# A change to a kernel

A Trainium2 kernel in Tile. Each change is traced through the code before it is run; then its result is given, and at the end why.

## The inputs

From the reference program:

~~~python
D_MODEL = 1024
BATCH = 1
SEQ = 256
DEPTH = 2
DEC_BATCH = 1
DEC_SEQ = 512
PAST_LEN = 128
M_HEADS = 4
M_QK_DIM = 256
M_V_DIM = 256
M_CHUNK = 128
M_IN = 2 * M_HEADS * M_QK_DIM + 2 * M_HEADS * M_V_DIM + 4 * M_HEADS
A_HEADS = 16
A_KV_HEADS = 4
A_GROUP = A_HEADS // A_KV_HEADS
A_HEAD_DIM = 64
WINDOW = 128
A_BLOCK = 128
A_SPAN = A_BLOCK + 2 * WINDOW
A_IN = A_HEADS * A_HEAD_DIM + 2 * A_KV_HEADS * A_HEAD_DIM
NUM_BUCKETS = 32
MAX_DISTANCE = 128
D_FF = 2816
CONV_WIDTH = 3
EPS = 1e-6
N_MIXERS = 2
N_MLSTM_LAYERS = (DEPTH + 1) // 2
N_ATTN_LAYERS = DEPTH // 2
kernel_name = 'hybrid_mlstm_swa_convffn_encoder'
_drawn_inputs = setup_inputs
def setup_inputs(seed: int = 0) -> dict:
    key = jax.random.key(seed)
    ks = jax.random.split(key, 24)
    nrm = lambda k, shape, s: jax.random.normal(k, shape, jnp.float32) * s
    d = D_MODEL
    ig_bias = nrm(ks[6], (N_MLSTM_LAYERS, 2, 1, M_HEADS), 0.1)
    f_bias = 3.0 + 3.0 * jax.random.uniform(ks[7], (N_MLSTM_LAYERS, 2, 1, M_HEADS), jnp.float32)
    b_gate = jnp.concatenate([ig_bias, f_bias], axis=2).reshape(N_MLSTM_LAYERS, 4 * M_HEADS)
    return {
        'x_prompt': nrm(ks[0], (BATCH, SEQ, d), 1.0),
        'x_sample': nrm(ks[1], (DEC_BATCH, DEC_SEQ, d), 1.0),
        'c_prompt': nrm(ks[2], (BATCH, d), 1.0),
        'c_sample': nrm(ks[3], (DEC_BATCH, d), 1.0),
        'adaln_w': nrm(ks[4], (DEPTH, d, 6 * d), 0.5 * d ** -0.5),
        'adaln_b': nrm(ks[5], (DEPTH, 6 * d), 0.02),
        'norm_g': 1.0 + nrm(ks[8], (DEPTH, 2, d), 0.05),
        'mlstm_w_in': nrm(ks[9], (N_MLSTM_LAYERS, d, M_IN), d ** -0.5),
        'mlstm_b_gate': b_gate,
        'mlstm_head_g': 1.0 + nrm(ks[10], (N_MLSTM_LAYERS, M_HEADS, M_V_DIM), 0.05),
        'mlstm_w_out': nrm(ks[11], (N_MLSTM_LAYERS, M_HEADS * M_V_DIM, d), (M_HEADS * M_V_DIM) ** -0.5),
        'attn_w_in': nrm(ks[12], (N_ATTN_LAYERS, d, A_IN), d ** -0.5),
        'attn_sink': nrm(ks[13], (N_ATTN_LAYERS, A_HEADS), 0.5),
        'attn_w_out': nrm(ks[14], (N_ATTN_LAYERS, A_HEADS * A_HEAD_DIM, d), (A_HEADS * A_HEAD_DIM) ** -0.5),
        'rel_bias': nrm(ks[15], (NUM_BUCKETS, A_HEADS), 0.5),
        'ffn_w_up': nrm(ks[16], (DEPTH, d, 2 * D_FF), d ** -0.5),
        'ffn_conv_w': nrm(ks[17], (DEPTH, CONV_WIDTH, 2 * D_FF), CONV_WIDTH ** -0.5),
        'ffn_conv_b': nrm(ks[18], (DEPTH, 2 * D_FF), 0.02),
        'ffn_w_down': nrm(ks[19], (DEPTH, D_FF, d), D_FF ** -0.5),
        'final_g': 1.0 + nrm(ks[20], (d,), 0.05),
    }
def setup_inputs(seed=0):
    import zlib
    import numpy as np
    out = dict(_drawn_inputs(seed))
    spreads = {}
    factors = {'mlstm_head_g': 6.641, 'attn_sink': 40.988, 'rel_bias': 2.807, 'ffn_conv_b': 7.192}
    for name, (base, spread) in spreads.items():
        noise = np.random.default_rng([zlib.crc32(name.encode()), seed]).standard_normal(out[name].shape)
        drawn = base * np.exp(spread * noise) if base else spread * noise
        out[name] = __import__('jax').numpy.asarray(drawn.astype(out[name].dtype))
    for name, factor in factors.items():
        out[name] = (out[name] * factor).astype(out[name].dtype)
    return out
~~~

## The kernel

This version passes the check below. Parts that the changes do not touch are left out, as marked.

~~~python
from contextlib import ExitStack, contextmanager
import numpy as np
import concourse.bacc as bacc
import concourse.bass as bass
import concourse.tile as tile
from concourse import mybir
from concourse.bass_utils import run_bass_kernel_spmd
F32 = mybir.dt.float32
R = mybir.dt.float32r
AF = mybir.ActivationFunctionType
ALU = mybir.AluOpType
P = 128
D = 1024
KC = D // P
T = 768
SEQS = ((256, 768), (0, 256))
SAMPLE, PROMPT = (256, 768, 0), (0, 256, 1)
RANGES = ((256, 512, 0), (512, 768, 0), PROMPT)
H = T // 2
HALVES = ((0, H, None), (H, T, None))
GAP = 4
TG = T + GAP
DEPTH = 2
FF = 2816
FC = FF // P
NPART = FC // 2
EPS = 1e-6
LAG = 3
GROUP = 3
HELD = float("inf")
BIG = 1.0e30
WINDOW = 128
NG = 0
AB = NG + 32
CW = AB + 96
CB = CW + 264
HG = CB + 88
FG = HG + 8
SK = FG + 8
BG = SK + 16
CT = BG + 2
NCST = CT + 16
ID = 0
MF = ID + P
MB = MF + P
OH = MB + P
NKC = OH + 512
U_MIN = 0
U_MOUT = 16
U_AIN = 20
U_AOUT = 26
U_FFN = 30
N_UNITS = U_FFN + DEPTH * NPART * 3
PAIRED = (0, 4, 1, 5, 2, 6, 3, 7)
def col(t):
    return t + (GAP if t >= 256 else 0)
def pieces(c0, c1):
    return [(max(c0, s0), min(c1, s1), q) for q, (s0, s1) in enumerate(SEQS) if max(c0, s0) < min(c1, s1)]
class Norm:
    def __init__(self, net, xt, rng, apply, on_pe=2, last=False, adds=None):
        self.net, self.xt, self.rng, self.apply = net, xt, rng, apply
        self.adds = adds or net.nc.gpsimd
        self.n = rng[1] - rng[0]
        self.sums = []
        self.on_pe = on_pe
        self.last = last
    def x(self, c):
        return self.xt[c // 4][:, c % 4, self.rng[0] : self.rng[1]]
    def square(self, c):
        net = self.net
        sq = net.tmp([P, self.n])
        net.nc.scalar.activation(sq, self.x(c), AF.Square)
        self.sums.append(sq)
        if 2 <= len(self.sums) and self.count < KC - self.on_pe:
            acc = self.sums[0]
            self.adds.tensor_tensor(acc, acc, self.sums.pop(), ALU.add)
        self.count += 1
    count = 0
    def stages(self):
        net, nc = self.net, self.net.nc
        yield 0.0
        nb = self.n // P
        pm = net.pa()
        for b in range(nb):
            for i, sq in enumerate(self.sums):
                net.mm(pm[:, 2 * b : 2 * b + 2], sq[:, b * P : (b + 1) * P], net.inv, i == 0, i == len(self.sums) - 1)
        r = net.nt.tile([P, nb], F32, tag="nr", name=net.nm("nr"), bufs=3)
        mean = pm[:, : 2 * nb].rearrange("p (b s) -> p b s", s=2)[:, :, 0]
        if self.last:
            nc.scalar.activation(r, mean, AF.Copy, bias=EPS)
        else:
            nc.vector.tensor_scalar(r, mean, EPS, None, ALU.add)
        nc.gpsimd.tensor_tensor(r, r, net.mhalf[:, :nb], ALU.pow)
        yield 2.0
        pr = net.pa()[:, : self.n]
        for b in range(nb):
            net.mm(pr[:, b * P : (b + 1) * P], r[:, b : b + 1].to_broadcast([P, P]), net.ident, True, True)
        yield from self.apply(self.x, pr, self.rng)
    def run(self):
        for c in range(KC):
            self.square(c)
        for _ in self.stages():
            pass
class Net:
    def __init__(self, tc, ctx, io):
        self.tc, self.nc, self.io = tc, tc.nc, io
        pool = lambda n, **k: ctx.enter_context(tc.tile_pool(name=n, bufs=1, **k))
# ... lines 108 to 115 left out
        self.n = 0
        self.fill = iter(())
        self.pend = []
    def start(self, rng, gen):
        self.pend.append([next(gen), rng, gen])
    def tick(self, us):
        for p in list(self.pend):
            if p[0] is not HELD:
                p[0] -= us
            if p[0] <= 0:
                p[0] = next(p[2], None)
                if p[0] is None:
                    self.pend.remove(p)
    def advance(self, rng, until=None):
        for p in list(self.pend):
            while p[1] == rng and p[0] != until:
                p[0] = next(p[2], None)
                if p[0] is None:
                    self.pend.remove(p)
                if until is None:
                    break
    def take(self, rng):
        (p,) = [p for p in self.pend if p[1] == rng]
        self.pend.remove(p)
        return p[2]
    def ready(self, rng):
        for p in list(self.pend):
            if p[1][0] < rng[1] and rng[0] < p[1][1]:
                for _ in p[2]:
                    pass
                self.pend.remove(p)
    def nm(self, s):
        self.n += 1
        return f"{s}_{self.n}"
    @contextmanager
    def banks(self, fixed):
        with self.tc.tile_pool(name="ps", bufs=1, space=bass.MemoryType.PSUM) as self.pb:
            self.bank = [self.pb.tile([P, 512], F32, name=self.nm("ps")) for _ in range(4)] if fixed else None
            yield
    def ps(self):
        if self.bank is None:
            return self.pb.tile([P, 512], F32, tag="ps", name=self.nm("ps"), bufs=4)
        self.turn += 1
        return self.bank[self.turn % 4]
    def pa(self):
        return self.psp.tile([P, 512], F32, tag="pa", name=self.nm("pa"), bufs=4)
    def slab(self, shape, dt=F32):
        return self.big.tile(shape, dt, tag="slab", name=self.nm("slab"), bufs=6)
    def tmp(self, shape, dt=F32):
        return self.nt.tile(shape, dt, tag="nt", name=self.nm("nt"), bufs=8)
    def cst(self, col, n=1):
        return self.cstt[:, col : col + n]
    def mm(self, out, lhsT, rhs, start, stop):
        self.nc.tensor.matmul(out, lhsT, rhs, start=start, stop=stop)
    def fp_copy_split(self, hi, lo, src, scale=None):
        nc = self.nc
        if scale is None:
            nc.scalar.copy(hi, src)
            return nc.vector.tensor_tensor(lo, src, hi.bitcast(F32), ALU.subtract)
        else:
            nc.scalar.activation(hi, src, AF.Copy, scale=scale)
            return nc.vector.scalar_tensor_tensor(lo, src, scale, hi.bitcast(F32), ALU.mult, ALU.subtract)
    def raw(self, src):
        t = self.stg.tile([P, 1024], F32, tag="raw", name=self.nm("raw"), bufs=5)
        self.nc.sync.dma_start(t, src)
        return t
    def load(self, u, h):
        return self.raw(self.io["w"][u, :, h * 1024 : (h + 1) * 1024])
    def split(self, src):
        hi = self.stg.tile([P, 1024], R, tag="whi", name=self.nm("whi"), bufs=3)
        lo = self.stg.tile([P, 1024], R, tag="wlo", name=self.nm("wlo"), bufs=3)
        self.fp_copy_split(hi, lo, src)
        return hi, lo
    def halves(self, u):
        for h in range(2):
            yield h, self.split(self.load(u, h))
    def step(self, gen, n=1):
        for _ in range(n):
            next(gen, None)
    def gemmT(self, w, q, act=None):
        for o in self.gemmT_steps(w, q, act):
            pass
        self.tick((5.2, 2.6)[q])
        return o
    def gemmT_steps(self, w, q, act=None):
        s0, s1 = SEQS[q]
        wh, wl = (t.rearrange("p (k m) -> p k m", k=KC) for t in w)
        ps = self.ps()
        o = ps[:, : s1 - s0]
        for k in range(KC):
            if act is None:
                ah, al = self.hh[:, k, s0:s1], self.hl[:, k, s0:s1]
            else:
                ah, al = act(k, s0, s1)
            self.mm(o, wh[:, k], ah, k == 0, False)
            self.mm(o, wh[:, k], al, False, False)
            self.mm(o, wl[:, k], ah, False, k == KC - 1)
            yield o
    def window(self, items):
        bank = {}
        for rng in RANGES:
# ... lines 217 to 219 left out
            for i, (w, consume) in enumerate(items):
                if (i, q) not in bank:
                    bank[i, q] = self.pa() if q else self.ps()
                wh, wl = (t.rearrange("p (k m) -> p k m", k=KC) for t in w)
                o = bank[i, q][:, c0 - s0 : c1 - s0]
# ... lines 225 to 230 left out
                if c1 == s1:
                    consume(q, bank[i, q][:, : s1 - s0])
    def gemmN(self, u, evac):
        ws = []
        for _, (hi, lo) in self.halves(u):
            ws.append((hi.rearrange("p (k m) -> p k m", k=4), lo.rearrange("p (k m) -> p k m", k=4)))
        for t in range(T // P):
            ps = self.ps()
            o = ps[:, :256]
            for k in range(KC):
                wh, wl = ws[k // 4]
                ah, al = self.hh[:, k, t * P : (t + 1) * P], self.hl[:, k, t * P : (t + 1) * P]
                self.mm(o, ah, wh[:, k % 4], k == 0, False)
                self.mm(o, al, wh[:, k % 4], False, False)
                self.mm(o, ah, wl[:, k % 4], False, k == KC - 1)
            evac(t, o)
    def setup(self):
        nc, io, cp = self.nc, self.io, self.cp
        self.cstt = cp.tile([P, NCST], F32, name="cstt")
        nc.sync.dma_start(self.cstt, io["cst"])
        self.kct = cp.tile([P, 3 * P], F32, name="kct")
        nc.sync.dma_start(self.kct[:, :P], io["kc"][:, :P])
        self.ident = self.kct[:, ID : ID + P]
        self.ones = cp.tile([P, P], F32, name="ones")
        nc.vector.memset(self.ones, 1.0)
        self.inv = cp.tile([P, 2], F32, name="inv")
        nc.vector.memset(self.inv, 1.0 / D)
        self.mhalf = cp.tile([P, 8], F32, name="mhalf")
        nc.vector.memset(self.mhalf, -0.5)
        self.silc = cp.tile([P, KC, 32], F32, name="silc")
# ... lines 261 to 264 left out
        self.mod = [cp.tile([P, 48, 2], F32, name=f"mod{l}") for l in range(DEPTH)]
        self.gain = [[cp.tile([P, KC, 2], F32, name=f"gain{l}{i}") for i in range(2)] for l in range(DEPTH)]
        self.zh = self.hp.tile([P, 4, 4, H], R, name="zh")
        self.zl = self.hp.tile([P, 4, 4, H], R, name="zl")
        flat = lambda z: z.rearrange("p a b c -> p (a b c)").rearrange("p (k t) -> p k t", k=KC)
        self.hh, self.hl = flat(self.zh), flat(self.zl)
    def load_x(self, src, ranges=RANGES, xt=None):
        xt = xt or [self.slab([P, 4, T]) for _ in range(2)]
        for c0, c1, _ in ranges:
            for i in range(2):
                self.nc.sync.dma_start(xt[i][:, :, c0:c1], src[:, 4 * i : 4 * i + 4, c0:c1])
        return xt
    def save_x(self, xt, dst, rng):
        c0, c1, _ = rng
        for i in range(2):
            self.nc.sync.dma_start(dst[:, 4 * i : 4 * i + 4, c0:c1], xt[i][:, :, c0:c1])
    def adaln(self, l, th):
        nc = self.nc
        hold = None
        def fetch(i):
            nonlocal hold
            k, h = divmod(i, 2)
            c0 = th * 2048 + h * 1024
            src = self.io["adaln_w"][l, k * P : (k + 1) * P, c0 : c0 + 1024]
            if k < 2:
                return self.raw(src)
            z = (i - 4) % 3
            if z == 0:
                hold = self.slab([P, 3, 1024])
            nc.sync.dma_start(hold[:, z], src)
            return hold[:, z]
        ps = self.ps()
        for i in range(2 * KC):
            k, h = divmod(i, 2)
            cur = fetch(i)
            for g in range(2):
# ... lines 301 to 303 left out
                )
            if i < 2 * KC - 1 and h:
                yield
        sb = self.stg.tile([P, 2, 256], F32, tag="raw", name=self.nm("sb"), bufs=5)
        sb = [sb[:, z] for z in range(2)]
# ... lines 309 to 320 left out
        if th == 0:
            for s in range(2):
# ... lines 323 to 329 left out
                )
        yield
    def adaln_g(self, l, grp):
        nc = self.nc
# ... lines 334 to 336 left out
        part = fetch(0)
        yield
        ps = self.ps()
        for k in range(KC):
# ... lines 341 to 348 left out
            if k < KC - 1:
                yield
        sb = self.stg.tile([P, 2, P], F32, tag="raw", name=self.nm("sb"), bufs=5)
        nc.vector.tensor_copy(sb[:, 0], ps[:, :P])
# ... lines 353 to 362 left out
        if i is not None:
            for s in range(2):
# ... lines 365 to 367 left out
                )
        yield
    def adaln_v(self, l, pool):
        nc = self.nc
# ... lines 372 to 376 left out
        raw = fetch(*rows[0])
        yield
        for grp, k in rows:
            if k == 0:
                acc = pool.tile([P, 2, 1024], F32, tag="ada", name=self.nm("ada"), bufs=1)
# ... lines 382 to 384 left out
            for s in range(2):
                w = self.silc[:, k, s : s + 1]
                if k == 0:
                    nc.vector.tensor_scalar(acc[:, s], row, w, None, ALU.mult)
                else:
                    stt(acc[:, s], row, w, acc[:, s], ALU.mult, ALU.add)
            if k < KC - 1:
                yield
                continue
            ps = self.ps()
# ... lines 395 to 398 left out
            sb = self.stg.tile([P, 2, 256], F32, tag="raw", name=self.nm("sb"), bufs=5)
# ... lines 400 to 413 left out
            if i is not None:
                for s in range(2):
# ... lines 416 to 418 left out
                    )
            yield
    def modulated(self, l, i):
        nc = self.nc
        def apply(x, pr, rng):
            c0, c1, q = rng
            for c in range(KC):
                t = self.tmp([P, c1 - c0])
                sh = self.mod[l][:, 24 * i + c, q : q + 1]
                nc.vector.scalar_tensor_tensor(t, x(c), self.gain[l][i][:, c, q : q + 1], pr, ALU.mult, ALU.mult)
                hi, lo = self.hh[:, c, c0:c1], self.hl[:, c, c0:c1]
                nc.scalar.activation(hi, t, AF.Identity, bias=sh)
                nc.vector.scalar_tensor_tensor(lo, t, sh, hi.bitcast(F32), ALU.add, ALU.subtract)
            return ()
        return apply
    def scaled(self, x, pr, rng):
        for c in range(KC):
            self.nc.vector.tensor_tensor(x(c), x(c), pr, ALU.mult)
        return ()
    def modulate(self, xt, rng, l, i):
        c0, c1, q = rng
        for c in range(KC):
            x = xt[c // 4][:, c % 4, c0:c1]
            self.nc.vector.tensor_scalar(
                x, x, self.gain[l][i][:, c, q : q + 1], self.mod[l][:, 24 * i + c, q : q + 1], ALU.mult, ALU.add
            )
            self.fp_copy_split(self.hh[:, c, c0:c1], self.hl[:, c, c0:c1], x)
    def output(self, x, pr, rng):
# ... lines 447 to 449 left out
        for c in range(KC):
            if c in (2, 5, 7):
                nc.scalar.activation(x(c), x(c), AF.Copy, scale=self.cst(FG + c))
                nc.gpsimd.tensor_tensor(x(c), x(c), side, ALU.mult)
            else:
                nc.vector.scalar_tensor_tensor(x(c), x(c), self.cst(FG + c), pr, ALU.mult, ALU.mult)
            self.nc.sync.dma_start(self.io["y"][:, c, rng[0] : rng[1]], x(c))
            if c % 2:
                yield 1.3
    def resid(self, xt, o, l, gc, c, rng):
        c0, c1, q = rng
        x = xt[c // 4][:, c % 4, c0:c1]
        self.nc.vector.scalar_tensor_tensor(x, o, self.mod[l][:, gc + c, q : q + 1], x, ALU.mult, ALU.add)
    def out_proj(self, u0, act, xt, l, apply):
        def tiles():
            kept = []
            for u in range(4):
                for h, w in self.halves(u0 + u):
                    kept.append(w)
                    yield 0, 2 * u + h, w
            for c in (5, 6, 7):
                yield 1, c, kept[c]
            yield 1, 4, self.split(self.load(u0 + 2, 0))
            for u in range(2):
                for h, w in self.halves(u0 + u):
                    yield 1, 2 * u + h, w
        norms = [Norm(self, xt, half, apply, last=True, adds=self.nc.vector) for half in HALVES]
        self.turn = 1
        for i, (z, c, w) in enumerate(tiles()):
            if i in (KC, 2 * KC - 1):
                yield
            c0, c1, _ = HALVES[z]
            o = self.ps()[:, : c1 - c0]
# ... lines 483 to 489 left out
    def product(self, o, w, act, c0, c1):
        wh, wl = (t.rearrange("p (k m) -> p k m", k=KC) for t in w)
        for k in range(KC):
            if act is None:
                ah, al = self.hh[:, k, c0:c1], self.hl[:, k, c0:c1]
            else:
                ah, al = act(k, c0, c1)
            self.mm(o, wh[:, k], ah, k == 0, False)
            self.mm(o, wh[:, k], al, False, False)
            self.mm(o, wl[:, k], ah, False, k == KC - 1)
    def mlstm(self, pool, gw, xt):
        nc, io = self.nc, self.io
        T6 = T // P
        G = 36
        A = self.slab([P, 4, T])
        B = self.slab([P, 4, T])
# ... lines 506 to 508 left out
        def gates(q, o):
            s0, s1 = SEQS[q]
            nc.scalar.activation(gi[:, s0:s1], o[0:G], AF.Identity, bias=self.cstt[0:G, BG : BG + 1])
            nc.scalar.activation(gf[:, s0:s1], o[64 : 64 + G], AF.Identity, bias=self.cstt[0:G, BG + 1 : BG + 2])
        def keep(t, i, c):
            def evac(q, o):
                s0, s1 = SEQS[q]
                self.fp_copy_split(t[:, 0, c, s0:s1], t[:, 1, c, s0:s1], o, (1.0 / 16.0, None)[i])
            return evac
        qt0 = self.slab([P, 2, 2, T], R)
        ws = [(gw, gates)] + [(w, keep(qt0, 0, c)) for c, w in self.halves(U_MIN)]
        self.load_x(io["x"], RANGES[2:], xt)
        nc.sync.dma_start(self.kct[:, P:], io["kc"][:, P : 3 * P])
# ... lines 522 to 524 left out
        self.start(PROMPT, norm.stages())
        self.window(ws)
        nc.scalar.preload_act_table_set("natural_log_exp_and_others")
        nc.scalar.activation(ex, gf, AF.Abs)
        nc.scalar.activation(ex, ex, AF.Exp, scale=-1.0)
        nc.scalar.activation(ex, ex, AF.Ln, bias=self.ones[0:G, 0:1])
        nc.vector.tensor_scalar(lf, gf, 0.0, None, ALU.min)
        nc.vector.tensor_tensor(lf, lf, ex, ALU.subtract)
        scan = nc.vector.tensor_tensor_scan
# ... lines 534 to 542 left out
        md = self.dp.tile([G, T], F32, name="mrows")
        nc.sync.dma_start(md, M)
        aT = pool.tile([P, T6, G], F32, name="aT")
        eT = pool.tile([P, T6, G], F32, name="eT")
        def columns(src, dst):
            pt = self.pa()[:, : T6 * G]
            for t in range(T6):
                nc.tensor.transpose(pt[:, t * G : (t + 1) * G], src[:, t * P : (t + 1) * P], self.ident[0:G, 0:G])
            nc.vector.tensor_copy(dst, pt.rearrange("p (t g) -> p t g", g=G))
        hsT = [self.slab([P, 4, T]) for _ in range(2)]
        for h in range(4):
# ... lines 554 to 565 left out
            for i in range(2):
                if h == 0 and i == 0:
                    qk.append(qt0)
                    continue
                t = self.slab([P, 2, 2, T], R)
                for c, w in self.halves(U_MIN + 3 * h + i):
                    for q in range(2):
                        keep(t, i, c)(q, self.gemmT(w, q))
                        if h and (q <= c or h > 1):
                            self.step(self.fill)
                    if h:
                        self.step(self.fillp)
                qk.append(t)
            qt, kt = qk
            def values():
                v = self.slab([P, 2, T6, 258], R)
                nc.vector.memset(v[:, 0, :, 256:258].bitcast(F32), 1.0)
                nc.vector.memset(v[:, 1, :, 256:258].bitcast(F32), 0.0)
                def evac(t, o):
                    self.fp_copy_split(v[:, 0, t, :256], v[:, 1, t, :256], o)
                    if t % 2 == 0:
                        self.step(self.fill)
                    elif h:
                        self.step(self.fillp)
                self.gemmN(U_MIN + 3 * h + 2, evac)
                return v
            if h == 0:
                v = values()
                columns(a, aT)
            pts = {}
            for q, (s0, s1) in enumerate(SEQS):
                n = (s1 - s0) // P
                for j in range(n):
                    kj = s0 // P + j
                    ks = slice(kj * P, (kj + 1) * P)
                    S = self.pa()[:, : s1 - s0]
# ... lines 602 to 605 left out
                    w = (n + 1) * P
                    nb = (j + 1) * P
                    E = pool.tile([P, 640], F32, tag="E", name=self.nm("E"), bufs=2)
                    ab = aT[:, kj, 32 + h : 33 + h]
                    af = aT[:, kj, h : h + 1]
                    act = nc.scalar.activation
                    if j:
                        act(E[:, : j * P], mb[:, 1, s0 : s0 + j * P], AF.Exp, bias=ab, scale=-1.0)
                    act(E[:, j * P : nb], mb[:, 3, ks], AF.Exp, bias=ab, scale=-1.0)
                    act(E[:, nb : nb + P], mb[:, 2, ks], AF.Exp, bias=af, scale=-1.0)
                    if j < n - 1:
                        act(E[:, nb + P : w], mb[:, 0, (kj + 1) * P : s1], AF.Exp, bias=af, scale=-1.0)
                    nc.vector.tensor_tensor(E[:, :nb], S[:, :nb], E[:, :nb], ALU.mult)
                    nc.vector.tensor_tensor(E[:, nb:w], S[:, j * P :], E[:, nb:w], ALU.mult)
                    if q == 0:
                        t = [pool.tile([P, 640], R, tag="PT", name=self.nm("PT"), bufs=8) for _ in range(2)]
                        self.fp_copy_split(t[0][:, :w], t[1][:, :w], E[:, :w])
                        pts[q, j, 0] = [x[:, nb:w] for x in t]
                        pts[q, j, 1] = [x[:, :nb] for x in t]
                    else:
                        for d, cols in ((0, slice(nb, w)), (1, slice(0, nb))):
                            m = cols.stop - cols.start
                            pts[q, j, d] = [self.tmp([P, m], R) for _ in range(2)]
                            self.fp_copy_split(*pts[q, j, d], E[:, cols])
            if h:
                v = values()
            if h == 0:
                nc.vector.tensor_tensor(F, F, M, ALU.add)
                nc.scalar.activation(F, F, AF.Exp, scale=-1.0)
                columns(F, eT)
            ss = pool.tile([P, T6], F32, tag="ss", name=self.nm("ss"), bufs=2)
            for q, (s0, s1) in enumerate(SEQS):
# ... lines 638 to 640 left out
                for i in range(n):
                    ti = s0 // P + i
                    hs = pool.tile([P, 256], F32, tag="hs", name=self.nm("hs"), bufs=4)
                    hq.append(hs)
                    dn = pool.tile([P, 2], F32, tag="dn", name=self.nm("dn"), bufs=4)
                    out = []
                    for d in range(2):
                        o = self.pa()[:, :258]
                        js = range(0, i + 1) if d == 0 else range(i, n)
                        for j in js:
                            ph, pl = pts[q, j, d]
                            c0 = (i - j) * P if d == 0 else i * P
                            tj = s0 // P + j
                            self.mm(o, ph[:, c0 : c0 + P], v[:, 0, tj], j == js[0], False)
# ... lines 655 to 663 left out
                    sq = pool.tile([P, 256], F32, tag="sq", name=self.nm("sq"), bufs=1)
# ... lines 665 to 682 left out
        for u in range(4):
            for c, w in self.halves(U_MIN + 12 + u):
                ch = 2 * u + c
                for q, (s0, s1) in enumerate(SEQS):
                    o = self.gemmT(w, q)
                    self.step(self.fill)
                    sg = pool.tile([P, s1 - s0], F32, tag="E", name=self.nm("sg"), bufs=2)
                    nc.scalar.activation(sg, o, AF.Sigmoid)
# ... lines 691 to 693 left out
    def swa(self, pool):
        nc, io = self.nc, self.io
        oh = pool.tile([33, 512], F32, tag="t", name="oh", bufs=4)
        nc.sync.dma_start(oh, io["kc"][0:33, OH : OH + 512])
        rb = pool.tile([33, 16], F32, name="rb")
        nc.vector.memset(rb[32:33], 1.0)
        nc.sync.dma_start(rb[0:32], io["rel_bias"])
        def halves2(o, hh, ll, p0):
            src = o[p0 : p0 + 64]
            for b in (p0, 64 - p0):
                nc.scalar.copy(hh[b : b + 64], src)
            for b in (p0, 64 - p0):
                nc.vector.tensor_tensor(ll[b : b + 64], src, hh[p0 : p0 + 64].bitcast(F32), ALU.subtract)
        kk = [self.slab([P, 2, 2, T], R) for _ in range(2)]
        def keys(c):
            def evac(q, o):
                s0, s1 = SEQS[q]
                for e in range(2):
                    halves2(o, kk[c][:, e, 0, s0:s1], kk[c][:, e, 1, s0:s1], 64 * e)
            return evac
        qts = [None] * 4
        def queries(u, c):
            if c == 0:
                qts[u] = self.slab([P, 4, T], R)
            qt = qts[u]
            def evac(q, o):
                s0, s1 = SEQS[q]
                for e in range(2):
                    src = o[64 * e : 64 * e + 64]
                    hi = qt[64 * e : 64 * e + 64, 2 * c + e, s0:s1]
                    lo = qt[64 - 64 * e : 128 - 64 * e, 2 * c + e, s0:s1]
                    nc.scalar.activation(hi, src, AF.Copy, scale=0.125)
                    nc.vector.scalar_tensor_tensor(lo, src, 0.125, hi.bitcast(F32), ALU.mult, ALU.subtract)
            return evac
        items = [(w, keys(c)) for c, w in self.halves(U_AIN)]
        rest = self.halves(U_AIN + 2)
        items.append((next(rest)[1], queries(0, 0)))
        self.window(items)
        pb = self.pa()[0:16]
        self.mm(pb, rb, oh, True, True)
        bs = pool.tile([16, 512], F32, tag="t", name="bs", bufs=4)
        nc.scalar.copy(bs, pb)
        bd = self.dp.tile([16, 512], F32, name="brow")
        nc.sync.dma_start(bd, bs)
        v = pool.tile([P, T // P, 256], F32, name="vn")
        self.gemmN(U_AIN + 1, lambda t, o: nc.scalar.copy(v[:, t], o))
        _, w = next(rest)
        evac = queries(0, 1)
        for q in range(2):
            evac(q, self.gemmT(w, q))
        att = [self.slab([P, 4, T]) for _ in range(2)]
        def project(u):
            for c, w in self.halves(U_AIN + 2 + u):
                evac = queries(u, c)
                for q in range(2):
                    for o in self.gemmT_steps(w, q):
                        yield
                    evac(q, o)
        def pack(c):
            for s0, s1 in SEQS:
                self.fp_copy_split(self.hh[:, c, s0:s1], self.hl[:, c, s0:s1], att[c // 4][:, c % 4, s0:s1])
        class Block:
            pass
        blocks = []
        for j in range(8):
            for q, (s0, s1) in enumerate(SEQS):
                n = (s1 - s0) // P
                for i in range(n):
                    b = Block()
                    b.j, b.q, b.i, b.n, b.s0, b.s1 = j, q, i, n, s0, s1
                    b.lo = max(0, i - 1)
                    b.nk = min(n - 1, i + 1) - b.lo + 1
                    b.K = b.nk * P
                    blocks.append(b)
        bias = {}
        po = {}
        def scores(b):
            j, kv = b.j, b.j // 2
            if j not in bias:
                bias[j] = []
                for e in range(2):
                    bt = pool.tile([P, 384], F32, tag="bt", name=self.nm("bt"), bufs=3)
                    row = bd[2 * j + e : 2 * j + e + 1]
                    nc.sync.dma_start(
                        bt, bass.AP(tensor=row.tensor, offset=row.offset, ap=[[1, P], [1, 384]])
                    )
                    bias[j].append(bt)
            co = (b.lo - b.i + 1) * P
            k0 = b.s0 + b.lo * P
            q0 = b.s0 + b.i * P
            K = b.K
            b.t = t = pool.tile([P, 2, 384], F32, tag="t", name=self.nm("t"), bufs=4)
            st = pool.tile([P, 8], F32, tag="st", name=self.nm("st"), bufs=6)
            rm, mx, sm, rd = (st[:, 2 * z : 2 * z + 2] for z in range(4))
            for e in range(2):
                S = self.pa()[:, :K]
                qb = qts[j // 2][:, 2 * (j % 2) + e, q0 : q0 + P]
                for z in range(2):
                    self.mm(S, qb, kk[kv // 2][:, kv % 2, z, k0 : k0 + K], z == 0, z == 1)
                nc.vector.tensor_tensor_reduce(
                    out=t[:, e, :K], in0=S, in1=bias[j][e][:, 384 - co - K : 384 - co][:, ::-1], op0=ALU.add, op1=ALU.max,
                    scale=1.0, scalar=-BIG, accum_out=rm[:, e : e + 1],
                )
            sk = self.cst(SK + 2 * j, 2)
            nc.vector.tensor_tensor(mx, rm, sk, ALU.max)
            nc.vector.tensor_tensor(rd, sk, mx, ALU.subtract)
            nc.vector.tensor_scalar(mx, mx, -1.0, None, ALU.mult)
            for e in range(2):
                nc.scalar.activation(
                    t[:, e, :K], t[:, e, :K], AF.Exp, bias=mx[:, e : e + 1], accum_out=sm[:, e : e + 1]
                )
            nc.scalar.activation(rd, rd, AF.Exp)
            nc.vector.tensor_tensor(rd, rd, sm, ALU.add)
            nc.vector.reciprocal(rd, rd)
            for e in range(2):
                nc.gpsimd.tensor_scalar(t[:, e, :K], t[:, e, :K], rd[:, e : e + 1], 1.0, ALU.mult, ALU.mult)
        def flip(b):
            b.pt = pool.tile([P, 2, 384], F32, tag="pt", name=self.nm("pt"), bufs=5)
            for e in range(2):
                pp = self.pa()[:, : b.K]
                for kb in range(b.nk):
                    ks = slice(kb * P, (kb + 1) * P)
                    nc.tensor.transpose(pp[:, ks], b.t[:, e, ks], self.ident)
                if e:
                    nc.vector.tensor_copy(b.pt[:, e, : b.K], pp)
                else:
                    nc.scalar.copy(b.pt[:, e, : b.K], pp)
        def values(b):
            j, kv = b.j, b.j // 2
            if b.i == 0:
                po[j, b.q] = self.ps()
            o = po[j, b.q]
            for kb in range(b.nk):
                for e in range(2):
                    self.mm(
                        o[64 * e : 64 * e + 64, b.i * P : (b.i + 1) * P],
                        v[:, b.s0 // P + b.lo + kb, kv * 64 : (kv + 1) * 64],
                        b.pt[:, e, kb * P : (kb + 1) * P],
                        kb == 0,
                        kb == b.nk - 1,
                    )
            if b.i == b.n - 1:
                nc.scalar.copy(att[j // 4][:, j % 4, b.s0 : b.s1], o[:, : b.s1 - b.s0])
        fill = iter(())
        nb = len(blocks)
        packed = 0
        for x in range(nb + LAG + 1):
            if x < nb:
                if x % 12 == 0:
                    for _ in fill:
                        pass
                    u = x // 12 + 1
                    fill = project(u) if u < 4 else iter(())
                scores(blocks[x])
            for _ in range(3):
                next(fill, None)
            if LAG <= x < nb + LAG:
                flip(blocks[x - LAG])
            if x > LAG and (x - LAG) % GROUP == 0:
                for b in blocks[x - LAG - GROUP : x - LAG]:
                    values(b)
                if x >= 36 and b.i == b.n - 1 and b.q == 1:
                    while packed <= b.j:
                        pack(packed)
                        packed += 1
        return None
    B11, B21, T2, T3, T1, T4, B22 = range(7)
    def quarter(self, i):
        y = lambda z: z.rearrange("p j k t -> p (j k) t")
        if i < 2:
            return [[y(z)[:, 4 * i + k] for k in range(4)] for z in (self.yh, self.yl)]
        if i < 6:
            return [[y(z)[:, 4 * i - 8 + k] for k in range(4)] for z in (self.zh, self.zl)]
        return self.b22
    def combined(self, l, i, pool):
        nc = self.nc
        one = lambda dt: pool.tile([P, H], dt, tag="bq", name=self.nm("bq"), bufs=8)
        full = {}
        def put(j, k, src):
            hi, lo = self.quarter(j)
            return self.fp_copy_split(hi[k], lo[k], src)
        def modulate(b, c, x, pr, rng):
            c0, c1, _ = rng
            for p0, p1, q in pieces(c0, c1):
                s = slice(p0 - c0, p1 - c0)
                sh = self.mod[l][:, 24 * i + c, q : q + 1]
                nc.vector.scalar_tensor_tensor(
                    b[:, s], x(c)[:, s], self.gain[l][i][:, c, q : q + 1], pr[:, s], ALU.mult, ALU.mult
                )
                nc.scalar.activation(b[:, s], b[:, s], AF.Identity, bias=sh)
        def apply(x, pr, rng):
            if rng[0] == 0:
                for c in range(KC):
                    full[c] = one(F32)
                    modulate(full[c], c, x, pr, rng)
                    put((self.B11, self.B21)[c // 4], c % 4, full[c])
                return
            (_, _, q), = pieces(*rng[:2])
            held = self.slab([P, KC, H])
            stt = nc.vector.scalar_tensor_tensor
            sh = lambda c: self.mod[l][:, 24 * i + c, q : q + 1]
            dsh = pool.tile([P, 4], F32, name="dsh")
            nc.vector.tensor_tensor(
                dsh, self.mod[l][:, 24 * i + 4 : 24 * i + 8, q], self.mod[l][:, 24 * i : 24 * i + 4, q], ALU.subtract
            )
            def scale(c):
                stt(held[:, c], x(c), self.gain[l][i][:, c, q : q + 1], pr, ALU.mult, ALU.mult)
            late = []
            def put_late(j, k, src):
                hi, lo = self.quarter(j)
                nc.scalar.copy(hi[k], src)
                flush()
                late.append((lo[k], src, hi[k].bitcast(F32)))
            def flush():
                while late:
                    nc.vector.tensor_tensor(*late.pop(), ALU.subtract)
            for k in range(4):
                scale(k)
                stt(full[k], held[:, k], sh(k), full[k], ALU.add, ALU.subtract)
                put_late(self.T1, k, full[k])
                yield HELD
            scale(4)
            flush()
            for k in range(1, 4):
                scale(4 + k)
            yield HELD
            for k in range(4):
                stt(full[k], held[:, 4 + k], sh(4 + k), full[k], ALU.add, ALU.subtract)
                put_late(self.T2, k, full[k])
                yield HELD
            for k in range(4):
                nc.vector.tensor_tensor(full[4 + k], full[4 + k], full[k], ALU.subtract)
                put_late(self.T4, k, full[4 + k])
                yield HELD
            self.b22 = [[one(R) for _ in range(4)] for _ in range(2)]
            for k in range(4):
# ... lines 930 to 932 left out
                stt(lo, held[:, 4 + k], sh(4 + k), hi.bitcast(F32), ALU.add, ALU.subtract)
            yield HELD
            for k in range(4):
                stt(held[:, k], held[:, 4 + k], dsh[:, k : k + 1], held[:, k], ALU.add, ALU.subtract)
                put_late(self.T3, k, held[:, k])
                yield HELD
            flush()
            yield HELD
        return apply
    def quarters(self, o, w, j, start):
        hi, lo = self.quarter(j)
        wh, wl = (t.rearrange("p (k m) -> p k m", k=4) for t in w)
        mm = self.nc.tensor.matmul
        for k in range(4):
            mm(o, wh[:, k], hi[k], start=start and k == 0, stop=False, skip_group_check=True)
            mm(o, wh[:, k], lo[k], start=False, stop=False, skip_group_check=True)
            mm(o, wl[:, k], hi[k], start=False, stop=k == 3, skip_group_check=True)
        self.tick(2.1)
    def evict(self, r, o):
        for p0, p1, _ in pieces(0, H):
            self.nc.scalar.copy(r[:, col(p0) : col(p0) + p1 - p0], o[:, p0:p1])
    def outset(self, o, w, r1):
        part = lambda i: [t[:, 512 * i : 512 * (i + 1)] for t in w]
        self.quarters(o, part(0), self.B11, True)
        self.nc.scalar.copy(r1[:, col(H) :], o)
        yield
        self.quarters(o, part(1), self.B21, False)
        self.evict(r1, o)
    def pair(self, pool, u, bank, rows, rest=False):
# ... lines 962 to 966 left out
        tt(q[2], q[2], q[3], ALU.add)
        if not rest:
            wa = self.split(ra)
        tt(q[0], q[2], q[0], ALU.subtract)
        tt(q[1], q[1], q[0], ALU.subtract)
        s1h, s1l = (pool.tile([P, 512], R, tag=t, name=self.nm(t), bufs=1) for t in ("s1h", "s1l"))
        part = lambda w, i: [t[:, 512 * i : 512 * (i + 1)] for t in w]
        fork = r1[:, col(H) :]
        if not rest:
            fork = a = bank(0)
            self.quarters(a, part(wa, 0), self.B11, True)
# ... lines 978 to 984 left out
        def fifth():
            self.quarters(e, (s1h, s1l), self.T1, True)
            nc.scalar.copy(p5, e)
        if not rest:
            fifth()
        self.quarters(b, part(wc, 0), self.T2, False)
        d = bank(3)
        nc.scalar.copy(d, b)
        if rest:
            fifth()
        else:
            self.quarters(a, part(wa, 1), self.B21, False)
            self.evict(r1, a)
# ... lines 998 to 1005 left out
    def prepare(self, u0, l):
# ... lines 1007 to 1014 left out
        self.fp_copy_split(*wa, self.load(u0 + 1, 0))
        for i in range(0 if l else 2):
            self.fp_copy_split(*ahead[i], self.load(u0 + 3 + i, 0))
        return wa, ahead, spare
    def head(self, u0, last_tile, pool, urows, mark, early):
        nc = self.nc
        part = lambda w, i: [t[:, 512 * i : 512 * (i + 1)] for t in w]
        wa2, ahead, spare = early
        done = spare is None
        spare = spare or self.slab([P, 3072], R)
        s1 = [
            [pool.tile([P, 512], R, tag=t, name=self.nm(t), bufs=1) for t in ("s1h", "s1l")],
# ... lines 1027 to 1031 left out
        ra[1], rb[1] = (self.load(u0 + 1, h) for h in range(2))
        ah = [None if done else self.load(u0 + 3 + i, 0) for i in range(2)]
        q = [[t[:, 512 * i : 512 * (i + 1)] for t in ab for i in range(2)] for ab in zip(ra, rb)]
        wa, wc, wb = [None, wa2], [None] * 2, [None] * 2
# ... lines 1036 to 1039 left out
        def sums(i):
            tt = nc.vector.tensor_tensor
            s2, s4, s1_, a22 = q[i]
            tt(s1_, s1_, a22, ALU.add)
            nc.scalar.copy(s1[i][0], s1_)
            tt(s2, s1_, s2, ALU.subtract)
            tt(s4, s4, s2, ALU.subtract)
            tt(s1[i][1], s1_, s1[i][0].bitcast(F32), ALU.subtract)
            tt(s1_, a22, s2, ALU.subtract)
        def split(src, to=None):
            hi, lo = to or (self.stg.tile([P, 1024], R, tag=t, name=self.nm(t), bufs=3) for t in ("whi", "wlo"))
            nc.scalar.copy(hi, src)
            return (hi, lo), lambda: nc.vector.tensor_tensor(lo, src, hi.bitcast(F32), ALU.subtract)
# ... lines 1053 to 1057 left out
        for _ in last_tile:
            pass
        norm = self.take(HALVES[1])
        step = lambda n=1: [next(norm, None) for _ in range(n)]
        if not done:
            self.fp_copy_split(*ahead[0], ah[0])
        first = self.outset(fixed(0), wa[0], rows[0][0])
        next(first)
        step()
        sums(1)
        wc[1] = self.split(ra[1])
        next(first, None)
        step()
        pa = lambda: self.pa()[:, :H]
        second = self.outset(pa(), wa[1], rows[1][0])
        next(second)
        step()
        third = self.outset(pa(), ahead[0], urows[1][:, 0])
        next(third)
        step()
        if not done:
            self.fp_copy_split(*ahead[1], ah[1])
        next(second, None)
        step()
        next(third, None)
        fourth = self.outset(pa(), ahead[1], urows[1][:, 2])
        next(fourth)
        fork = lambda i: nc.scalar.copy(banks[i][1], rows[i][0][:, col(H) :])
        fork(0)
# ... lines 1087 to 1090 left out
        step()
        next(fourth, None)
        step()
        banks.append([pa() for _ in range(3)])
# ... lines 1095 to 1131 left out
    def ffn(self, l, xt, pool, last_tile, apply, keep=None):
        nc = self.nc
        u0 = U_FFN + l * NPART * 3
        early = self.prepare(u0, l)
        next(last_tile)
        urows = [self.slab([P, 4, TG]) for _ in range(2)]
        for urow in urows:
            nc.gpsimd.memset(urow[:, :, 256 : 256 + GAP], 0.0)
        behind = []
        def conv(u, y, ch):
            cb = self.cst(CB + l * 44 + ch)
            w = lambda tap: self.cst(CW + (l * 44 + ch) * 3 + tap)
            nc.scalar.activation(y, u, AF.Identity, bias=cb, scale=w(1))
            stt = nc.vector.scalar_tensor_tensor
            stt(y[:, 1:], u[:, :-1], w(0), y[:, 1:], ALU.mult, ALU.add)
            stt(y[:, :-1], u[:, 1:], w(2), y[:, :-1], ALU.mult, ALU.add)
        def up(p):
            urow = urows[0] if p == 0 else urows[1]
            fixed = lambda i: self.bank[i][:, :H]
            if p == 0:
                eng = mybir.EngineType
                self.ready(HALVES[0])
                with self.tc.manual_schedule(engines={eng.PE, eng.Activation, eng.DVE}):
                    behind[:] = self.head(u0, last_tile, pool, urows, mark, early)
            for i in range(2):
                if p:
                    rows = [urow[:, 2 * i + j] for j in range(2)]
                    with ExitStack() as order:
                        for ins in behind[2 * i :] if p == 1 else ():
                            order.enter_context(self.tc.issue_after(ins))
                        self.pair(pool, u0 + 3 * p + i, fixed, rows, rest=p == 1)
                if i == 0:
                    yrow = self.slab([P, 4, TG])
                    g = self.slab([P, 2, 2, TG], R)
                for j in range(2):
                    y = yrow[:, 2 * i + j]
                    conv(urow[:, 2 * i + j], y, i * FC + 2 * p + j)
                    if i == 0:
                        nc.scalar.activation(y, y, AF.Silu)
                    else:
                        nc.gpsimd.tensor_tensor(y, y, yrow[:, j], ALU.mult)
                        self.fp_copy_split(g[:, 0, j], g[:, 1, j], y)
            return g
        def mark(t):
            hi, _ = self.quarter(self.B11)
            self.mm(t, hi[0][:, :P], hi[0], True, True)
        def down(p, g):
            ws = (w for _, w in self.halves(u0 + 3 * p + 2))
            chunk = lambda w, i: [t[:, 512 * i : 512 * (i + 1)] for t in w]
            def tile(w, c, rng):
                s0, s1, _ = rng
                o = self.pa()[:, : s1 - s0]
                cs = slice(c % 4 * P, (c % 4 + 1) * P)
                for i in range(2):
                    wh, wl = chunk(w, i)
                    gh, gl = (g[:, z, i, col(s0) : col(s0) + s1 - s0] for z in range(2))
                    self.mm(o, wh[:, cs], gh, i == 0, False)
                    self.mm(o, wh[:, cs], gl, False, False)
                    self.mm(o, wl[:, cs], gh, False, i == 1)
                self.resid(xt, o, l, 40, c, rng)
            if p < NPART - 1:
                for h, w in enumerate(ws):
                    for rng in SAMPLE, PROMPT:
                        for c in range(4 * h, 4 * h + 4):
                            tile(w, c, rng)
                return
            ws = list(ws)
            for rng in RANGES:
                norm = Norm(self, xt, rng, apply, last=keep is None and rng is RANGES[-1], adds=None if keep is not None else nc.vector)
                for c in range(KC):
                    tile(ws[c // 4], c, rng)
                    norm.square(c)
                    if keep is not None or rng is not RANGES[-1] or c < 3:
# ... lines 1205 to 1215 left out
    def run(self):
        tc = self.tc
        self.setup()
        with self.banks(False), tc.tile_pool(name="mlstm", bufs=1) as pool:
            act = self.first(pool)
        xs = self.dp.tile([P, KC, T], F32, name="xs")
        for l in range(DEPTH):
            if l == 1:
                with self.banks(False), tc.tile_pool(name="swa", bufs=1) as pool:
                    act = self.swa(pool)
            with self.banks(True), tc.tile_pool(name="ffn", bufs=1) as pool:
                self.yh = pool.tile([P, 2, 4, H], R, name="yh")
                self.yl = pool.tile([P, 2, 4, H], R, name="yl")
# ... lines 1229 to 1250 left out
        def chain(*gens):
            for g in gens:
                yield from g
        self.fillp = chain(*(self.adaln_g(0, grp) for grp in range(2, 6)))
        self.fill = self.adaln_v(1, pool)
        act = self.mlstm(pool, gates, xt)
        for _ in chain(self.fillp, self.fill):
            pass
        return act
def _colpack(a):
    a = a.reshape(a.shape[:-1] + (-1, P))
    return np.moveaxis(a, -1, 0).reshape(P, -1)
def _unit_T(w):
    return w.reshape(KC, P, 2, P).transpose(1, 2, 0, 3).reshape(P, 2048)
def _unit_N(w):
    return w.reshape(KC, P, 256).transpose(1, 0, 2).reshape(P, 2048)
def _unit_D(w):
    return w.reshape(2, P, 2, 512).transpose(1, 2, 0, 3).reshape(P, 2048)
def _buckets():
    out = np.zeros(511, np.int64)
    edges = [8, 12, 16, 23, 32, 46, 64, 91]
    for i in range(511):
        rel = i - 255
        n = abs(rel)
        b = n if n < 8 else 7 + sum(n >= e for e in edges)
        out[i] = b + (16 if rel > 0 else 0)
    return out
def _shape_constants():
    kc = np.zeros((P, NKC), np.float32)
    kc[:, ID : ID + P] = np.eye(P, dtype=np.float32)
    s = np.arange(P)[:, None]
    t = np.arange(P)[None, :]
    kc[:, MF : MF + P] = np.where(s > t, BIG, 0.0)
    kc[:, MB : MB + P] = np.where(s < t, BIG, 0.0)
    b = _buckets()
    kc[b, OH + 510 - np.arange(511)] = 1.0
    rel = 255 - np.arange(511)
    kc[32, OH : OH + 511] = np.where(np.abs(rel) > WINDOW, -BIG, 0.0)
    return kc
# ... lines 1290 to 1341 left out
def build(arr):
    from contextlib import ExitStack
    nc = bacc.Bacc("TRN2", target_bir_lowering=False, num_devices=1, dynamic_dma_scratch_size=1024)
    io = {
        n: nc.dram_tensor(f"in_{n}_dram", a.shape, mybir.dt.from_np(a.dtype), kind="ExternalInput").ap()
        for n, a in arr.items()
    }
    io["y"] = nc.dram_tensor("out_0_dram", (P, KC, T), F32, kind="ExternalOutput").ap()
    with tile.TileContext(nc, schedule_with_timeline_sim=True) as tc, ExitStack() as ctx:
        Net(tc, ctx, io).run()
    return nc
def kernel(**inputs):
    arr = _pack({n: np.asarray(a) for n, a in inputs.items()})
    nc = build(arr)
    r = run_bass_kernel_spmd(nc, [{f"in_{n}_dram": a for n, a in arr.items()}], core_ids=[0])
    y = r.results[0]["out_0_dram"].transpose(1, 0, 2).reshape(D, T).T
    return (
        np.ascontiguousarray(y[0:256]).reshape(1, 256, D),
        np.ascontiguousarray(y[256:768]).reshape(1, 512, D),
    )
~~~

## The check

Each version is built for the chip and then run in the instruction-level simulator with its race detector on. The run must end, and the outputs must be finite and agree with the reference within bounds. A version can fail by a data race, a semaphore race, a deadlock, NaN or inf, wrong values, a read of memory that it has not written, or a refusal by the build. The simulator fills memory that was never written with NaN and refuses most reads of bytes that still belong to an earlier tile. Tile gives a tile its slot at its first write; tiles of one tag take their slots in the order in which the code first writes them, while other ready work may be reordered; a deadlock over slots is found when the kernel is built.

## Change 1, to the kernel above

~~~diff
--- before.py
+++ after.py
@@ -27,6 +27,7 @@
 EPS = 1e-6
 LAG = 3
 GROUP = 3
+AHEAD = 6
 HELD = float("inf")
 BIG = 1.0e30
 WINDOW = 128
@@ -737,14 +738,18 @@
         nc.sync.dma_start(bd, bs)
         v = pool.tile([P, T // P, 256], F32, name="vn")
         self.gemmN(U_AIN + 1, lambda t, o: nc.scalar.copy(v[:, t], o))
-        _, w = next(rest)
-        evac = queries(0, 1)
-        for q in range(2):
-            evac(q, self.gemmT(w, q))
         att = [self.slab([P, 4, T]) for _ in range(2)]
-        def project(u):
-            for c, w in self.halves(U_AIN + 2 + u):
-                evac = queries(u, c)
+        def weights():
+            yield next(rest)[1]
+            for u in range(1, 4):
+                for _, w in self.halves(U_AIN + 2 + u):
+                    yield w
+        def project():
+            ws = weights()
+            nxt = next(ws)
+            for j in range(1, 8):
+                w, nxt = nxt, next(ws, None)
+                evac = queries(j // 2, j % 2)
                 for q in range(2):
                     for o in self.gemmT_steps(w, q):
                         yield
@@ -834,28 +839,25 @@
                     )
             if b.i == b.n - 1:
                 nc.scalar.copy(att[j // 4][:, j % 4, b.s0 : b.s1], o[:, : b.s1 - b.s0])
-        fill = iter(())
+        fill = project()
         nb = len(blocks)
-        packed = 0
-        for x in range(nb + LAG + 1):
-            if x < nb:
-                if x % 12 == 0:
-                    for _ in fill:
-                        pass
-                    u = x // 12 + 1
-                    fill = project(u) if u < 4 else iter(())
-                scores(blocks[x])
-            for _ in range(3):
-                next(fill, None)
-            if LAG <= x < nb + LAG:
-                flip(blocks[x - LAG])
-            if x > LAG and (x - LAG) % GROUP == 0:
-                for b in blocks[x - LAG - GROUP : x - LAG]:
-                    values(b)
-                if x >= 36 and b.i == b.n - 1 and b.q == 1:
-                    while packed <= b.j:
-                        pack(packed)
-                        packed += 1
+        packed = done = 0
+        with self.tc.manual_schedule(engines={mybir.EngineType.PE}):
+            for x in range(nb + LAG + 1):
+                while done < min(113, AHEAD + (x + 1) * (113 - AHEAD) // 40):
+                    next(fill, None)
+                    done += 1
+                if x < nb:
+                    scores(blocks[x])
+                if LAG <= x < nb + LAG:
+                    flip(blocks[x - LAG])
+                if x > LAG and (x - LAG) % GROUP == 0:
+                    for b in blocks[x - LAG - GROUP : x - LAG]:
+                        values(b)
+                    if x >= 36 and b.i == b.n - 1 and b.q == 1:
+                        while packed <= b.j:
+                            pack(packed)
+                            packed += 1
         return None
     B11, B21, T2, T3, T1, T4, B22 = range(7)
     def quarter(self, i):
~~~

### Trace

1. The diff, hunk by hunk.
 - Hunk 1 adds `AHEAD = 6`.
 - Hunk 2 removes the early `gemmT` of `queries(0, 1)` and its ticks. It adds `weights()` (tags `raw` 5, `whi`/`wlo` 3) and one `project()` for head pairs 1 to 7, writing `ps` tiles and `qts`.
 - Hunk 3 replaces the drain every 12 trips with a quota on `done`, moves filling before `scores`, and wraps the loop in `manual_schedule(engines={PE})`. No tag, shape or `bufs` changes.

2. Generator contents. `weights()` yields 1 + 3*2 = 7 pairs: the second half of U_AIN+2, then both halves of U_AIN+3, +4 and +5. `project` takes one before the loop. At j=1, w is the second half of U_AIN+2 and the evac is `queries(0, 1)`. At j=2, w is U_AIN+3 half 0 with `queries(1, 0)`. At j=7, w is U_AIN+5 half 1 with `queries(3, 1)`, and `next(ws, None)` returns None, which is never used. Each weight meets the same columns as before. `rest` had yielded only its first half, so `next(rest)` is the right one.

3. Count of steps. Each j runs two q of KC=8 yields, so 16 per j and 112 in all. The evac of j, q=0 runs inside call 16(j-1)+9, and that of q=1 inside call 16j+1. The last evac is call 112+1 = 113, which agrees with the constant 113.

4. Does a block read `qts` columns before they are written? Block x has j = x//6, q=0 for the first four and q=1 for the last two. `scores` reads `qts[j // 2][:, 2 * (j % 2) + e, ...]`, so it needs 16j-7 calls at x=6j and 16j+1 calls at x=6j+4. The quota is 6 + floor(107(x+1)/40).
 - x=0: 8 calls; j=0 comes from `window`, so nothing is needed.
 - x=6: 24, needs 9. x=10: 35, needs 17.
 - x=12: 40, needs 25. x=16: 51, needs 33.
 - x=18: 56, needs 41. x=22: 67, needs 49.
 - x=24: 72, needs 57. x=28: 83, needs 65.
 - x=30: 88, needs 73. x=34: 99, needs 81.
 - x=36: 104, needs 89. x=40: 113, needs 97. x=42: 113, needs 105. x=46: 113, needs 113.
 Filling precedes `scores` within the trip, so every read is traced after its writer. `qts[u]` is also assigned, at c == 0, before use.

5. Does `pack` overwrite `self.hh`/`self.hl` while projections still need the normalised input? The old loop drained at x=36. Now at x=36 only 104 calls are done, so j=7 is unfinished. The pack condition at x=36 looks at b = blocks[32]: 32 % 6 = 2, so q=0, i=2, and it is false. The next group is x=39, with b = blocks[35]: j=5, q=1, i=1, true. At x=39 the quota is 6 + 40*107//40 = 113, met at the top of the trip. All projection reads are therefore traced before the first pack write, and the remaining hazard is an ordinary write after read that Tile orders. The line `while done < min(113, ...)` standing above the pack closes it, with no trip to spare.

6. Slab slots, tag of 6. First writes in order: kk0, kk1, qts0 (window), qts1 at call 25 (x=7), att0 when block 3 is evacuated (x=9), qts2 at call 57 (x=19), qts3 at call 89 (x=31), att1 when block 27 is evacuated (x=33). The seventh, qts3, can take qts0, last read by `scores(11)`. The eighth, att1, can take kk0 (j 0 to 3, last read at x=23) or qts1 (x=23). All releasing readers lie earlier in program order, so fixing PE to that order makes no cycle here. Slabs from the preceding layer are handled in left-out lines; the order of first writes among these eight is the same as in the old loop (old qts1 x=2, att0 x=9, qts2 x=14, qts3 x=26, att1 x=33).

7. Weight slots. Prefetch holds w and nxt, two of three `whi`/`wlo`. Splitting w(j+1) reuses w(j-2), whose matmuls ended in earlier calls. `raw` has five, each released by its split. Nothing waits on a later PE instruction.

8. PE order against PSUM slots. `ps` has four: one open projection tile plus one open `po` at a time (blocks 3 to 5 close `po[0,0]`, then open and close `po[0,1]`). Older ones wait only for ACT/DVE evacuations of matmuls already issued. `pa` has four: `scores` takes two, freed by `tensor_tensor_reduce`; `flip` takes two, freed by the copies. `flip(x-3)` needs probabilities computed from earlier PE work. No resource of an earlier PE instruction is freed by a later one.

9. SBUF ring tags in program order. `t` (4): `scores(x)` needs t(x-4), last read by `flip(x-4)` in trip x-1; live are x-3 to x, four. `pt` (5): at x=6 flips 0 to 3 are live, four, then `values` frees three. `bt` (3): the second tile of j+1 reuses the first of j, whose readers are done by block 6j+5. All fit.

10. Accumulation flags. The Trainium skill's PSUM page says a `first_mm` clears the bits of its whole bank on the quadrants written. Projection groups stay open across `scores`, `flip` and `values`, but in their own live bank. In `values`, e=0 and e=1 write partitions 0-63 and 64-127, distinct quadrants, and column group i closes before i+1 starts. The bank holding a projection is never shared with a live tile.

11. Removed ticks. `gemmT` called `self.tick`. Could a pending norm now be stranded? `gemmN(U_AIN + 1, ...)` never ticks, yet it reads `hh` over all T straight after `window`, so the norms must already be complete there. The omitted lines of `window` are not guessed at, but no later tick is relied on for data.

12. Legality. `mybir.EngineType.PE` is the name the FFN already uses through `eng`, and `manual_schedule` takes a set there too. ACT, DVE, Pool and DMA remain Tile's to order. `b` is bound by the `for` before `b.i` is read. At x=51, `flip` is skipped and blocks 45 to 47 are handled; b.j = 7 packs the rest.

13. Weighing. No fault was found. The riskiest new access is the pack of `hh` at x=39 against the j=7 projection, closed by the quota reaching 113 in the same trip before it. Second is the read of qts3 at x=46, which needs all 113 calls and has them since x=39. Residual doubt lies in how the builder treats manual order on PE alone together with slot waits. The forecast is a pass.

Verdict before the run: it passes the check (chance of passing: 86 in 100).

### Result

The version passed the check. It also gave the right result on a Trainium2 chip.

## Why change 1 passed

A near version read memory that it had not written, or went out of bounds:

~~~text
RuntimeError: Attempt to read data for sbuf tensor slab_1590_11663 (id: 1085) accessed memory that's potentially conflicting with
  - slab_1319_9893 (line 164, 
~~~

From that version to this one:

~~~diff
--- before.py
+++ after.py
@@ -845,5 +845,5 @@
         with self.tc.manual_schedule(engines={mybir.EngineType.PE}):
             for x in range(nb + LAG + 1):
-                while done < min(112, AHEAD + (x + 1) * (112 - AHEAD) // 40):
+                while done < min(113, AHEAD + (x + 1) * (113 - AHEAD) // 40):
                     next(fill, None)
                     done += 1
@@ -859,6 +859,4 @@
                             pack(packed)
                             packed += 1
-        for _ in fill:
-            pass
         return None
     B11, B21, T2, T3, T1, T4, B22 = range(7)
~~~

The place that decides is the end of the filling. `project()` yields 7 × 2 × 8 = 112 times, and each `evac(q, o)` runs only on the call after its eighth yield. The write of `queries(3, 1)` for q=1 therefore sits in call 113. `scores(blocks[46])` is the first to read those bytes: `qts[3]`, head columns 2 and 3, tokens 0 to 255. The bound `min(113, ...)` reaches 113 at x=39, seven trips earlier.

The near version capped the loop at 112 and ran `for _ in fill: pass` only after it. All the matmuls were traced in time, but the last evacuation was traced after blocks 46 and 47 had read its target. `qts[3]` already had its slot from call 89, so the unwritten part still belonged to an earlier slab. The simulator refused a read of `slab_1590_11663` as conflicting with `slab_1319_9893`. That the first is `qts[3]` is likely; the message does not name the role of either tile.

The deciding rule is program order, which comes from the code: Tile can order a read only behind a write traced before it. The check's rule on bytes of an earlier tile makes the miss visible. The near version on a chip: not run.

The trace in hindsight. Steps 3 and 4 decided it: they place the last evacuation in call 113 and the read that needs it at x=46, and step 13 names that read as the second risk. It is exactly what the near version broke. The quotas, the pack at x=39 and the slab order recount as written. Step 11 rested partly on left-out lines of `window`, inferring finished norms from the later `gemmN`. The doubt in step 13 about manual order on PE alone together with slot waits is settled for this version by the build and the correct chip result.

To carry over. When a generator that evacuates after its last yield is driven by a counted quota, count the calls as yields plus one, and check that the call holding each write is traced before the first read of those bytes.
